# A change to a kernel

A Trainium2 kernel in raw Bass. Each change is traced through the code before it is run; then its result is given, and at the end why.

## The inputs

From the reference program:

~~~python
D_MODEL = 1024
BATCH = 1
SEQ = 256
DEPTH = 1
DA_HEADS = 8
DA_HEAD_DIM = 64
DA_V_DIM = 2 * DA_HEAD_DIM
DA_QK_W = DA_HEADS * 2 * DA_HEAD_DIM
DA_V_W = DA_HEADS * DA_V_DIM
Q_BLOCK = 128
DIL_PAIRS = ((128, 1), (512, 4), (2048, 16))
DIL_HEADS_PER_GROUP = 4
DIL_HEADS = DIL_HEADS_PER_GROUP * len(DIL_PAIRS)
DIL_HEAD_DIM = 64
DIL_W = DIL_HEADS * DIL_HEAD_DIM
DIL_OUT_W = DIL_HEADS_PER_GROUP * DIL_HEAD_DIM
N_BRANCH = 2
IN_COLS = 2 * DA_QK_W + DA_V_W + 3 * DIL_W + N_BRANCH * D_MODEL
ROPE_THETA = 500000.0
ROT_DIM = 16
D_FF = 2816
EPS = 1e-6
NEG = -1e30
N_META = 16
D_HY = 512
HY_GROUPS = 8
HY_SHORT = 3
HY_EMB = 33
HY_BANDS = (HY_EMB - 1) // 2
HY_FFN = 64
HY_TARGET = 1e-2
HY_DECAY_HI = 0.3
HY_DECAY_LO = 1.5
D_RG = 1024
RG_HEADS = 8
RG_HEAD_DIM = D_RG // RG_HEADS
RG_CONV = 4
RG_C = 8.0
PEER_HEADS = 8
N_KEYS = 128
N_EXPERTS = N_KEYS * N_KEYS
D_KEY = 256
D_HALF = D_KEY // 2
PEER_TOPK = 16
PEER_CHUNK = 16
D_IN = 3 * D_HY + 2 * D_RG + 2 * D_MODEL
def setup_inputs(seed=0):
    out = dict(first_inputs(seed))
    for name, value in second_inputs(seed + 1).items():
        if name != "x":
            out[name + "_2"] = value
    return out
def setup_inputs(seed=0):
    import zlib
    import numpy as np
    out = dict(_drawn_inputs(seed))
    spreads = {}
    factors = {'g_final_2': 8.287,
     'g_mix_2': 2.815,
     'b_gate_2': 7.675,
     'hy_conv_b_2': 2.895,
     'hy_b1_2': 2.889,
     'hy_freq_2': 8.0,
     'rg_gate_b_2': 27.47,
     'g_ffn_2': 30.728,
     'rg_conv_b_2': 6.03}
    for name, (base, spread) in spreads.items():
        noise = np.random.default_rng([zlib.crc32(name.encode()), seed]).standard_normal(out[name].shape)
        drawn = base * np.exp(spread * noise) if base else spread * noise
        out[name] = __import__('jax').numpy.asarray(drawn.astype(out[name].dtype))
    for name, factor in factors.items():
        out[name] = (out[name] * factor).astype(out[name].dtype)
    return out
~~~

## The kernel

This version passes the check below. Parts that the changes do not touch are left out, as marked.

~~~python
import math
from contextlib import ExitStack
import numpy as np
import concourse.bass as bass
from concourse import mybir
F32 = mybir.dt.float32
F32R = mybir.dt.float32r
I32 = mybir.dt.int32
U32 = mybir.dt.uint32
ALU = mybir.AluOpType
ACT = mybir.ActivationFunctionType
AX = mybir.AxisListType
P = 128
D = 1024
KT = D // P
T = 256
NM = 16
L = T + NM
FF = 2816
FT = FF // P
EPS = 1e-6
DA_H = 8
DH = 64
DIL = ((1, 64), (4, 64), (16, 64))
DIL_H = 4
# ... lines 26 to 29 left out
HY = 512
HYT = HY // P
HB = 16
FW = 64
RT = D // P
RG_C = 8.0
PH = 8
NK = 128
NA = 42
TOPK = 16
NS = 6
NW = 3
CW = 1024
SIX = ("ffn1", "qk", "va", "vd", "ffn2", "rgx", "hyena", "wq")
# ... lines 44 to 48 left out
START, N_CHUNKS = {}, 0
for _name, _n in STAGES:
    START[_name] = N_CHUNKS
    N_CHUNKS += _n
def _split_plan():
    by, hi, lo, before, slot = [], [], [], [], []
    turn, wide = 0, False
    made = {"hi": 0, "pool": 0, "dve": 0}
    for name, n in STAGES:
        for r in range(n):
# ... lines 59 to 69 left out
            turn = 3 if name in SIX and not wide else turn
# ... lines 71 to 88 left out
COL, N_COLS = {}, 0
for _name, _n in COLUMNS:
    COL[_name] = N_COLS
# ... lines 92 to 101 left out
def build(nc, x_d, meta_d, pos_d, stream_d, cols_d, w1_d, w2_d, w3_d, zt_d, decay_d, dft_d, idft_d, mask_d, sq_d, keys_d, out_d):
    with ExitStack() as ctx:
# ... lines 104 to 109 left out
        def sem(name):
            return ctx.enter_context(nc.semaphore(name))
        ring = sb("ring", [P, NS, CW])
# ... lines 113 to 115 left out
        cols = sb("cols", [P, N_COLS])
        square = sb("square", [P, 3, P])
        ident, swap, ones = square[:, 0, :], square[:, 1, :], square[:, 2, :]
# ... lines 119 to 122 left out
        small = sb("small", [P, 256])
        arena = sb("arena", [P, NK * T])
# ... lines 125 to 129 left out
        h_parts = over("h_hi", "sq", 0, [P, KT, L]), over("h_lo", "h", 0, [P, KT, L])
        VALUES_AT, MAPS_AT = 9472, 19712
        oa_parts = over("oa_parts", "arena", VALUES_AT, [P, 2, DA_H, T])
        ffn_part = over("ffn_part", "arena", VALUES_AT + 2 * DA_H * T, [P, 2, 2, T])
        merged_parts = over("merged_parts", "arena", MAPS_AT, [P, 2, KT, T])
# ... lines 135 to 137 left out
        ps = ctx.enter_context(nc.psum_tensor("ps", [P, 8, 512], F32))
# ... lines 139 to 151 left out
        def col(name, n=0):
            at = COL[name] + n
            return cols[:, at:at + 1]
# ... lines 155 to 171 left out
        zt, w1, w2, w3 = s.take(L), s.take(FW), s.take(FW), s.take(2 * HY)
        arg, turn, hdn = s.take(L), s.take(L), s.take(L)
        decay = s.take(3, 2, HY)
        kfb, ksum, kdif = s.take(2, HY), s.take(3, HY), s.take(3, HY)
        assert s.at <= HI_AT
        s = Space(arena)
        rope_c, rope_s = s.take(T), s.take(T)
        posi = s.take(T)
        ang, angq = s.take(T), s.take(T)
        silu, act = s.take(2, T), s.take(2, T)
        first = s.at
        raw, rot = s.take(2, T), s.take(2, T)
        qk = s.take(28, T)
        va, vd = s.take(2, D), s.take(2, 3 * DIL_H * DH)
        sg = s.take(16, T)
# ... lines 187 to 190 left out
        dl_p.append(Space(da_p.rearrange("p a b c -> p (a b c)")).take(3, 2, T))
        assert s.at <= HI_AT
# ... lines 193 to 198 stand in the diff
        s.take(DA_H, T)
        merged = s.take(KT, T)
        s = Space(arena)
        rgx = s.take(RT, L)
# ... lines 203 to 235 left out
        landed = [sem(f"landed{i}") for i in range(NS)]
        chunk_done = sem("chunk_done")
        hi_ready = sem("hi_ready")
        lo_pool, lo_dve = sem("lo_pool"), sem("lo_dve")
        h_hi, h_lo = sem("h_hi"), sem("h_lo")
        oa_hi, oa_lo, merged_hi, merged_lo = sem("oa_hi"), sem("oa_lo"), sem("merged_hi"), sem("merged_lo")
# ... lines 242 to 244 left out
        loaded_const = sem("loaded_const")
# ... lines 246 to 248 left out
        sq_ready, ssq_ready, std_ready = sem("sq_ready"), sem("ssq_ready"), sem("std_ready")
        rstd_ready, rstd_spread = sem("rstd_ready"), sem("rstd_spread")
# ... lines 251 to 256 stand in the diff
        rope_arg, rope_sin = sem("rope_arg"), sem("rope_sin")
        silu_ready, act_ready = sem("silu_ready"), sem("act_ready")
        act_gated, act_hi = sem("act_gated"), sem("act_hi")
        raw_copied, swapped, qk_ready = sem("raw_copied"), sem("swapped"), sem("qk_ready")
        v_copied, gate_copied = sem("v_copied"), sem("gate_copied")
# ... lines 262 to 266 left out
        sg_ready, merged_ready = sem("sg_ready"), sem("merged_ready")
# ... lines 268 to 280 left out
        N_CONST = 8
        def acc(n):
            return ps[:, n // 2, (n % 2) * T:(n % 2 + 1) * T]
# ... lines 284 to 291 left out
        def real(buf, k):
            return buf[:, k, NM:L]
        def ffn_up(base, j):
            return base + (1 if j == 0 else 3 * j)
        def ffn_down(base, j):
            return base + (3 * FT - 1 if j == FT - 1 else 3 * j + 4)
        def hi_part(c):
            if c >= START["experts"]:
# ... lines 300 to 306 stand in the diff
            return ps[:, (1, 3)[n] if n < 2 else 4 + n % 2, :]
        def squares_at(n):
            return squared if n in (0, 2, 4) else sq
        def later(n, i, step):
            return i * step + n if step else n
# ... lines 312 to 321 left out
        def i_tmp(d):
            return rgx[:, :, 0:(L if d == 0 else T)]
        def gl_tile(pe, tile, m):
            pe.wait_ge(in2_copied, 5 * RT + RT + m - 1)
            tile(START["gl"] + m, ps[:, 4 + m % 2, 0:T], lambda k: (h_parts[0][:, k, NM:L], h_parts[1][:, k, NM:L])).then_inc(chunk_done, 1)
# ... lines 327 to 336 stand in the diff
                for m in range(NS):
                    sp.wait_ge(chunk_done, i * NS + (m + 1))
                    sp.dma_start(ring[:, m, :], stream_d[bass.ds(i * NS + (NS + m), 1), :, :].rearrange("a p n -> p (a n)")).then_inc(landed[m], 16)
            for c in range(NS + whole * NS, N_CHUNKS):
                sp.wait_ge(chunk_done, c - NS + 1)
                sp.dma_start(ring[:, c % NS, :], stream_d[c]).then_inc(landed[c % NS], 16)
            for n in range(KT // 2):
                sp.wait_ge(h_ready, 2 * KT + 2 * n + 2)
# ... lines 345 to 347 left out
        def _(pool):
            def lo(c, i=0, his=0, los=0):
                if LO[c] > 1:
                    pool.wait_ge(lo_pool, later(LO[c] - 1, i, los))
                pool.wait_ge(hi_ready, later(HI[c], i, his))
                nc.gpsimd.tensor_tensor(ring_lo[:, c % NS, :], ring[:, c % NS, :], hi_part(c).bitcast(F32), ALU.subtract).then_inc(lo_pool, 1)
# ... lines 354 to 396 left out
        def _(act_e):
            steps = [0]
            def link(ins):
                steps[0] += 1
                ins.then_inc(act_step, 1)
                act_e.wait_ge(act_step, steps[0])
# ... lines 403 to 406 left out
            def squared_in(n, k, src, w=T):
                A(squares_at(n)[:, k, 0:w], src, ACT.Square).then_inc(sq_ready, 1)
# ... lines 409 to 415 left out
            def gained(n, name, half):
                for k in range(KT):
                    if k == 2:
                        root(n, T, half)
                    A(h[:, k, 0:T], acc(k), ACT.Copy, scale=col(name, k)).then_inc(gy_ready, 1)
            def scaled_hi(n, k, name):
                A(h_parts[0][:, k, NM:L], real(x, k), ACT.Copy, scale=col(name, k)).then_inc(h_hi, 1)
                squared_in(n, k, real(x, k))
            def down_squares(n, f, base):
                for b in range(KT // 2):
# ... lines 426 to 431 stand in the diff
            def hi(c, i=0, step=0):
                act_e.wait_ge(landed[c % NS], later(16 * (c // NS + 1), i, step // NS * 16))
                if BEFORE[c] is not None:
                    act_e.wait_ge(chunk_done, later(BEFORE[c] + 1, i, step))
                A(hi_part(c), ring[:, c % NS, :], ACT.Copy).then_inc(hi_ready, 1)
            todo = [0]
            def hi_to(c):
                for n in range(todo[0], c + 1):
                    if BY[n]:
                        hi(n)
                todo[0] = c + 1
            def input_hi(ready, w=T):
                for k in range(KT):
                    act_e.wait_ge(h_ready, ready + k + 1)
                    A(h_parts[0][:, k, L - w:L], h[:, k, L - w:L], ACT.Copy).then_inc(h_hi, 1)
            act_e.wait_ge(loaded_cols, 16)
# ... lines 448 to 459 stand in the diff
            act_e.dma_start(w1[0:2 * HB + 1, :], w1_d).then_inc(loaded_const, 16)
            act_e.dma_start(w2[0:FW, :], w2_d).then_inc(loaded_const, 16)
            act_e.dma_start(w3[0:FW + 1, :], w3_d).then_inc(loaded_const, 16)
            act_e.dma_start(decay, decay_d).then_inc(loaded_const, 16)
            act_e.dma_start(dft, dft_d).then_inc(loaded_const, 16)
            act_e.dma_start(idft, idft_d).then_inc(loaded_const, 16)
            def ffn(f, base):
# ... lines 467 to 491 stand in the diff
                act_e.wait_ge(x_ready, k + 1)
                scaled_hi(2, k, "g_pre_mix")
                if k == 3:
                    hi_to(START["qk"] + 4)
            hi_to(START["qk"] + 5)
            root(2, T)
# ... lines 498 to 513 stand in the diff
            hi_to(START["vd"] + 4)
            act_e.wait_ge(chunk_done, START["vd"])
            act_e.wait_ge(r_kept, 2)
            for b in range(4):
                A(va[:, b // 2, (b % 2) * 512:(b % 2 + 1) * 512], ps[:, b, :], ACT.Copy, scale=rstd_t[:, b // 2:b // 2 + 1]).then_inc(v_copied, 1)
# ... lines 519 to 562 left out
            for hd in range(DA_H):
                act_e.wait_ge(oa_ready, hd + 1)
                A(oa_parts[:, 0, hd, :], oa[:, hd, :], ACT.Copy).then_inc(oa_hi, 1)
            act_e.wait_ge(gate_copied, 2 * KT)
            A(sg[:, :, :], sg[:, :, :], ACT.Sigmoid).then_inc(sg_ready, 1)
# ... lines 568 to 574 stand in the diff
                    hi_to(START["ffn2"] + 3)
                    sqrt_table()
                act_e.wait_ge(chunk_done, START["out1"] + 2 * b + 2)
                squared_in(3, 2 * b, acc(2 * b))
                squared_in(3, 2 * b + 1, acc(2 * b + 1))
            gained(3, "g_post_mix", False)
            for k in range(KT):
                act_e.wait_ge(x_ready, KT + k + 1)
# ... lines 583 to 590 stand in the diff
            for k in range(KT):
                act_e.wait_ge(x_ready, 2 * KT + k + 1)
                squared_in(6, k, x[:, k, :], L)
                if k == 3:
                    hi_to(START["rgx"] + 4)
# ... lines 596 to 732 left out
        def _(dve):
            steps = [0]
            V = nc.vector
            def link(ins):
                steps[0] += 1
                ins.then_inc(dve_step, 1)
                dve.wait_ge(dve_step, steps[0])
# ... lines 740 to 753 left out
            def residual(n):
                inverse_root(n, T)
                for k in range(KT + 1):
# ... lines 757 to 760 left out
                    if k:
                        dve.wait_ge(dve_step, steps[0] - (k < KT))
                        V.tensor_tensor(real(x, k - 1), real(x, k - 1), h[:, k - 1, 0:T], ALU.add).then_inc(x_ready, 1)
            def scaled_lo(use, k, name):
                dve.wait_ge(h_hi, use * KT + k + 1)
                V.scalar_tensor_tensor(h_parts[1][:, k, NM:L], real(x, k), col(name, k), h_parts[0][:, k, NM:L].bitcast(F32), ALU.mult, ALU.subtract).then_inc(h_lo, 1)
            def reduce_angle(a, q):
                link(V.tensor_scalar(q, a, 1.0 / TWO_PI, ROUND, ALU.mult, ALU.add))
                link(V.tensor_scalar(q, q, -ROUND, None, ALU.add))
                link(V.scalar_tensor_tensor(a, q, -PI1, a, ALU.mult, ALU.add))
# ... lines 771 to 781 stand in the diff
                    V.tensor_tensor(h_parts[1][:, k, L - w:L], h[:, k, L - w:L], h_parts[0][:, k, L - w:L].bitcast(F32), ALU.subtract).then_inc(h_lo, 1)
            def lo(c, i=0, his=0, los=0):
                dve.wait_ge(hi_ready, later(HI[c], i, his))
# ... lines 785 to 796 stand in the diff
                dve.wait_ge(loaded_vec, 16 * 2)
                link(V.tensor_copy(ang, posi.bitcast(I32)))
                link(V.tensor_scalar(ang, ang, col("rope_inv"), None, ALU.mult))
                link(reduce_angle(ang, angq))
                link(V.scalar_tensor_tensor(angq, ang, -1.0, ang, ALU.mult, ALU.min))
                link(V.tensor_scalar(angq, angq, math.pi / 2, None, ALU.add))
                V.tensor_scalar(ang, ang, col("rope_sign"), None, ALU.mult).then_inc(rope_arg, 2)
            for n in (1, 2):
# ... lines 805 to 827 stand in the diff
                scaled_lo(1, k, "g_pre_mix")
            keep_rstd(2)
            dve.wait_ge(rope_sin, 2)
# ... lines 831 to 852 stand in the diff
                    fn = LT[m][1]
                    dve.wait_ge(flt_pe, 6 + m)
                    V.tensor_copy(kre[0:fn, m, :], ps[0:fn, 1, :]).then_inc(flt_k, 1)
                    V.tensor_copy(kim[0:fn, m, :], ps[0:fn, 2, :]).then_inc(flt_k, 1)
                if n == 25:
                    dve.wait_ge(lam_exp, 2)
# ... lines 859 to 866 left out
                    for odd in (13, 11, 9, 7, 5, 3, 1):
                        link(V.tensor_tensor(pl, pl, w2s, ALU.mult))
                        link(V.tensor_scalar(pl, pl, 1.0 / odd, None, ALU.add))
                    link(V.tensor_tensor(pl, pl, w, ALU.mult))
                    link(V.tensor_scalar(w, lam, -1.0, 0.0, ALU.mult, ALU.max))
                    link(V.scalar_tensor_tensor(pl, pl, 2.0, w, ALU.mult, ALU.add))
                    V.tensor_scalar(small[:, 160:176], pl, RG_C, None, ALU.mult).then_inc(sp_ready, 1)
# ... lines 874 to 882 stand in the diff
            for b in range(4):
                c0, cn = (b % 2) * 512, (512, 256)[b % 2]
                V.tensor_scalar(vd[:, b // 2, c0:c0 + cn], ps[:, 4 + b, 0:cn], rstd_t[:, b // 2:b // 2 + 1], None, ALU.mult).then_inc(v_copied, 1)
            def gate_scale(n):
                dve.wait_ge(chunk_done, START["gates"] + n + 1)
                V.tensor_tensor(sg[:, n, :], gate_bank(n), rstd_out[:], ALU.mult).then_inc(gate_copied, 1)
# ... lines 889 to 956 left out
            for hd in range(DA_H):
                dve.wait_ge(sub_spread, hd // 2 + 1)
                V.scalar_tensor_tensor(oa[:, hd, :], ot[:, hd, :], col("g_subln"), acc(hd), ALU.mult, ALU.mult).then_inc(oa_ready, 1)
            for hd in range(DA_H):
                dve.wait_ge(oa_hi, hd + 1)
                low_part(oa_parts, oa, hd).then_inc(oa_lo, 1)
            gate_scale(14)
# ... lines 964 to 980 stand in the diff
            keep_rstd(4)
# ... lines 982 to 985 left out
            for n in range(RT):
                dve.wait_ge(in2_copied, n + 1)
                for d in range(2):
                    w = [col("rg_conv_w_2", (4 * d + j) * RT + n) for j in range(4)]
                    dst = xc[d][:, n, :]
                    src = rgx[:, n, :] if d == 0 else rgx[:, n, NM:L]
# ... lines 992 to 1000 left out
            for n in range(12):
                dve.wait_ge(chunk_done, START["hyena"] + n + 1)
                src = hyena_bank(n)
                part = (2, 1, 0)[n // 4] * HYT + n % 4
# ... lines 1005 to 1080 left out
            for t in range(2):
                link(V.tensor_copy(tif[:, t, :, :], tiu[:, t, :, :]))
                pair = tv[:, t, :, :].rearrange("p (h c) k -> p h c k", c=2)
# ... lines 1084 to 1183 left out
        def _(pe):
            M = nc.tensor.matmul
# ... lines 1186 to 1192 left out
            def low(c, i=0, step=0):
                pe.wait_ge(lo_pool if BY[c] == "pool" else lo_dve, later(LO[c], i, step))
            def product(out, c, cols_at, parts, start, stop):
                w_hi, w_lo = hi_part(c)[:, cols_at:cols_at + P], ring_lo[:, c % NS, cols_at:cols_at + P]
                M(out, w_hi, parts[0], start=start, stop=False, skip_group_check=True)
                M(out, w_hi, parts[1], start=False, stop=False, skip_group_check=True)
                return M(out, w_lo, parts[0], start=False, stop=stop, skip_group_check=True)
            def tile(c, out, parts, ready=None):
                low(c)
                for k in range(KT):
                    if ready:
                        pe.wait_ge(ready[0], ready[1] + k + 1)
                    ins = product(out, c, k * P, parts(k), k == 0, k == KT - 1)
                return ins
            def h_real(k):
                return h_parts[0][:, k, NM:L], h_parts[1][:, k, NM:L]
            def h_all(k):
# ... lines 1210 to 1212 left out
            def sum_of(n, k, w=T):
                if n and k == 0:
                    pe.wait_ge(std_ready, n)
                pe.wait_ge(sq_ready, KT * n + k + 1)
                for t, (t0, tn) in enumerate(LT[0:2] if w == T else LT):
                    ins = M(ps[0:tn, 6, t:t + 1], squares_at(n)[:, k, t0:t0 + tn], ones[:, 0:1], start=(k == 0 and t == 0), stop=(k == KT - 1), skip_group_check=True)
                if k == KT - 1:
                    ins.then_inc(ssq_ready, 1)
            def spread_rstd(n, w=T):
                pe.wait_ge(rstd_ready, n + 1)
# ... lines 1223 to 1231 stand in the diff
                            low(c)
                        M(out, hi_part(c)[:, k * P:(k + 1) * P], parts(k)[0], start=(k == 0 and begins[m]), stop=False, skip_group_check=True)
                        M(out, ring_lo[:, c % NS, k * P:(k + 1) * P], parts(k)[0], start=False, stop=False, skip_group_check=True)
                    if n is not None and k:
# ... lines 1236 to 1264 stand in the diff
                    for t in range(KT):
# ... lines 1266 to 1293 stand in the diff
            spread_rstd(1)
            def swap_tile(n):
                pe.wait_ge(raw_copied, n + 1)
                if n >= 2:
                    pe.wait_ge(qk_ready, n - 1)
                if n == 0:
# ... lines 1300 to 1313 stand in the diff
                    if m:
                        pe.wait_ge(flt_k, 2 * m)
                    else:
                        pe.wait_ge(flt_sin, 2)
                    for d in range(2):
                        ins = M(ps[0:tn, 1 + d, :], hdn[0:FW + 1, t0:t0 + tn], w3[0:FW + 1, d * HY:(d + 1) * HY], start=True, stop=True)
                    ins.then_inc(flt_pe, 1)
                if n in (17, 20, 23):
                    m = (n - 17) // 3
                    f0, fn = LT[m]
                    pe.wait_ge(flt_k, 6 + 2 * m)
                    for d, src in ((0, ksum), (1, kdif)):
                        for k, (t0, tn) in enumerate(LT):
# ... lines 1327 to 1338 stand in the diff
                    between(m + 1)
# ... lines 1340 to 1346 stand in the diff
                for k in range(KT):
                    c = START[name] + k
                    low(c)
# ... lines 1350 to 1401 left out
            for j in range(DIL_H):
# ... lines 1403 to 1419 left out
                for n in range(6):
                    g, kt = n // 2, n % 2
                    at = (DIL_H * g + j) * DH
# ... lines 1423 to 1443 left out
            for n in range(KT):
                c = START["proj_b"] + n // 4
                ins = tile_whole(c, acc(n), lambda k: odt[:, k, :], 2, (n % 4) * 2 * P)
# ... lines 1447 to 1458 stand in the diff
            for k in range(KT - 2, KT):
                sum_of(3, k)
            spread_rstd(3)
            ffn(1, START["ffn2"])
            spread_rstd(5)
            for k in range(KT):
# ... lines 1465 to 1471 stand in the diff
            for n in range(12):
                pe.wait_ge(in2_copied, min(RT, 5 + n))
                if n >= 6:
                    pe.wait_ge(hy_conv, n - 5)
                tile(START["hyena"] + n, hyena_bank(n)[:, 0:L], h_all).then_inc(chunk_done, 1)
# ... lines 1477 to 1537 left out
            def key_scores(n):
# ... lines 1539 to 1543 left out
                    pe.wait_ge(sc_copied, 2 * (g - 1))
                for t in range(2):
# ... lines 1546 to 1552 stand in the diff
                tile(START["wq"] + n, wq_bank(n)[:, 0:T], h_real).then_inc(chunk_done, 1)
                for m in range(turned, min(turned + 2, n)):
# ... lines 1555 to 1558 left out
            def first(e, i=0, step=0):
                c = base + expert_u(e)
                low(c, i, step)
                for k in range(KT):
                    ins = product(ps[:, 4 + e % 2, 0:T], c, k * P, h_real(k), k == 0, k == KT - 1)
                ins.then_inc(chunk_done, 1)
            def second(e, begin=False, end=False, i=0, step=0):
                c = base + expert_v(e)
                low(c, i, step)
                pe.wait_ge(peer_act, later(e + 1, i, step))
                for t in range(KT):
                    ins = product(acc(t), c, t * P, (peer_part[0][:, e % 2, :], peer_part[1][:, e % 2, :]), begin and t % 2 == 0, end)
                    if end and t % 2 and t < KT - 1:
                        ins.then_inc(y_done, 1)
                ins.then_inc(chunk_done, 1)
# ... lines 1574 to 1623 left out
def _stream(i):
# ... lines 1625 to 1629 left out
    def mlp(gu, down):
        up = _by_tile(gu)
# ... lines 1632 to 1635 left out
    w2 = i["w_in_2"][0]
# ... lines 1637 to 1641 left out
    parts = (
# ... lines 1643 to 1678 left out
def _constants():
# ... lines 1680 to 1685 left out
    decay = np.exp(-t * deltas).astype(f32)
    back = decay.copy()
    back[0] = 0.0
# ... lines 1689 to 1695 left out
    for dil, half in DIL:
        seen = ((q - k) % dil == 0) & (abs(q - k) <= half * dil)
# ... lines 1698 to 1703 left out
    return {"zt": np.ascontiguousarray(z.T), "decay": _tiled(np.stack([decay, back], 1)), "dft": _tiled(dft), "idft": _tiled(idft),
            "mask": np.ascontiguousarray(np.stack(mask, 1)), "squares": np.ascontiguousarray(sq)}
# ... lines 1706 to 1728 left out
~~~

## The check

Each version is built for the chip and then run in the instruction-level simulator with its race detector on. The run must end, and the outputs must be finite and agree with the reference within bounds. A version can fail by a data race, a semaphore race, a deadlock, NaN or inf, wrong values, a read of memory that it has not written, or a refusal by the build. The simulator fills memory that was never written with NaN and refuses most reads of bytes that still belong to an earlier tile.

## Change 1, to the kernel above

~~~diff
--- before.py
+++ after.py
@@ -193,6 +193,7 @@
         odt = arena[:, 2 * T:4 * T].rearrange("p (a b) -> p a b", a=2)
         ffn_act = ffn_part[:, 0, :, :], ffn_part[:, 1, :, :]
         squared = arena[:, 7424:7424 + KT * T].rearrange("p (a b) -> p a b", a=KT)
+        warm = arena[:, 3328:3328 + T]
         eps_half, eps_full, spare = small[:, 240:241], small[:, 241:242], small[:, 242:243]
         s = Space(arena, first + 4 * T)
         oa = s.take(DA_H, T)
@@ -251,6 +252,7 @@
         sub_rstd, sub_spread = sem("sub_rstd"), sem("sub_spread")
         h_ready, x_ready = sem("h_ready"), sem("x_ready")
         y_done, gy_ready, r_kept, scaled, eps_set = sem("y_done"), sem("gy_ready"), sem("r_kept"), sem("scaled"), sem("eps_set")
+        warm_set = sem("warm_set")
         loaded_part = [sem(f"loaded_part{n}") for n in range(KT // 2)]
         flt_pe, flt_arg, flt_sin, flt_k = sem("flt_pe"), sem("flt_arg"), sem("flt_sin"), sem("flt_k")
         lam_prod, lam_sum, lam_exp = sem("lam_prod"), sem("lam_sum"), sem("lam_exp")
@@ -300,7 +302,9 @@
                 return peer_hi[:, SLOT[c], :]
             return main_hi[:, SLOT[c], :] if SLOT[c] < NW else more_hi[:, SLOT[c] - NW, :]
         def qk_bank(n):
-            return ps[:, (3, 0, 4, 5)[n % 4], :]
+            return ps[:, n - 3 if n in (4, 5) else (3, 0, 4, 5)[n % 4], :]
+        def mix_bank(n):
+            return ps[:, 4 + n % 4, 0:T]
         def rgx_bank(n):
             return ps[:, (4, 5, 0, 1)[n % 4], :]
         def wq_bank(n):
@@ -327,10 +331,9 @@
         block = ctx.enter_context(nc.Block())
         @block.sync
         def _(sp):
-            sp.dma_start(ring[:, 0, :], stream_d[0]).then_inc(landed[0], 16)
             for n in range(KT // 2):
                 sp.dma_start(x[:, 2 * n:2 * n + 2, NM:L], x_d[:, 2 * n:2 * n + 2, :]).then_inc(loaded_part[n], 16)
-            for c in range(1, NS):
+            for c in range(NS):
                 sp.dma_start(ring[:, c, :], stream_d[c]).then_inc(landed[c], 16)
             whole = (N_CHUNKS - NS) // NS
             with sp.Fori(0, whole) as i:
@@ -426,6 +429,7 @@
                     if b < KT // 2 - 1:
                         act_e.wait_ge(y_done, 3 * f + b + 1)
                     else:
+                        hi_to(base + 3 * FT + 3)
                         act_e.wait_ge(chunk_done, base + 3 * FT)
                     squared_in(n, 2 * b, acc(2 * b))
                     squared_in(n, 2 * b + 1, acc(2 * b + 1))
@@ -448,12 +452,14 @@
             act_e.wait_ge(eps_set, 2)
             sqrt_table()
             for k in range(KT):
-                if k == 2:
-                    hi_to(0)
                 if k % 2 == 0:
                     act_e.wait_ge(loaded_part[k // 2], 16)
-                scaled_hi(0, k, "g_pre_ffn1")
-            hi_to(2)
+                A(h_parts[0][:, k, NM:L], real(x, k), ACT.Copy, scale=col("g_pre_ffn1", k)).then_inc(h_hi, 1)
+            for k in range(KT):
+                if k % 4 == 0:
+                    hi_to(k // 4)
+                squared_in(0, k, real(x, k))
+            hi_to(5)
             root(0, T)
             act_e.dma_start(x[:, :, 0:NM], meta_d).then_inc(loaded_const, 16)
             act_e.dma_start(zt[0:2 * HB + 1, :], zt_d).then_inc(loaded_const, 16)
@@ -467,25 +473,35 @@
                 def one(n, buf):
                     act_e.wait_ge(scaled, n)
                     A(silu[:, buf, :], ps[:, 4 + buf, 0:T], ACT.Silu).then_inc(silu_ready, 1)
-                hi_to(base + 4)
+                def turn(m, i=0, step=0):
+                    for r in range(3 * m + 2, 3 * m + 5):
+                        hi(base + r, i, 3 * step)
+                    act_e.wait_ge(act_ready, i * 2 + (f * FT + m - 1) if step else f * FT + m - 1)
+                    one(i * 2 + (f * FT + m + 1) if step else f * FT + m + 1, m % 2)
+                if f:
+                    hi_to(base + 4)
                 one(f * FT + 1, 0)
                 hi_to(base + 7)
                 one(f * FT + 2, 1)
+                plain = 2
                 if f == 0:
                     act_e.wait_ge(rope_arg, 2)
                     A(rope_s, ang, ACT.Sin).then_inc(rope_sin, 1)
                     A(rope_c, angq, ACT.Sin).then_inc(rope_sin, 1)
-                with act_e.Fori(0, (FT - 2) // 2) as i:
-                    for m in (2, 3):
-                        for r in range(3 * m + 2, 3 * m + 5):
-                            hi(base + r, i, 6)
-                        act_e.wait_ge(act_ready, i * 2 + (f * FT + m - 1))
-                        one(i * 2 + (f * FT + m + 1), m % 2)
+                    for m in (2, 3, 4, 5):
+                        turn(m)
+                        if m % 2:
+                            act_e.wait_ge(flt_arg, m // 2)
+                            A(hdn[0:FW, :], arg[0:FW, :], ACT.Sin).then_inc(flt_sin, 1)
+                    plain = 6
+                with act_e.Fori(0, (FT - plain) // 2) as i:
+                    for m in (plain, plain + 1):
+                        turn(m, i, 2)
                 todo[0] = base + 3 * FT + 2
             ffn(0, START["ffn1"])
             act_e.dma_start(mask, mask_d).then_inc(loaded_mask, 16)
-            hi_to(START["qk"] + 3)
             sqrt_table()
+            hi_to(START["qk"] + 2)
             down_squares(1, 0, START["ffn1"])
             gained(1, "g_post_ffn1", True)
             for k in range(KT):
@@ -498,16 +514,13 @@
             def between(n):
                 if n == 0:
                     act_e.wait_ge(lam_sum, 1)
-                    A(small[:, 4:6], ps[:, 1, 0:2], ACT.Exp).then_inc(lam_exp, 1)
+                    A(small[:, 4:6], ps[:, 2, 0:2], ACT.Exp).then_inc(lam_exp, 1)
                     act_e.wait_ge(lam_e, 1)
                     A(small[:, 16:32], small[:, 32:48], ACT.Exp, scale=-1.0).then_inc(lam_exp, 1)
-                if n in (3, 6):
-                    act_e.wait_ge(flt_arg, n // 3)
-                    A(hdn[0:FW, :], arg[0:FW, :], ACT.Sin).then_inc(flt_sin, 1)
             for n in range(28):
                 act_e.wait_ge(chunk_done, START["qk"] + n + 1)
                 if n >= 2:
-                    act_e.wait_ge(qk_ready, n - 1)
+                    act_e.wait_ge(swapped, n - 1)
                 A(raw[:, n % 2, :], qk_bank(n)[:, 0:T], ACT.Copy).then_inc(raw_copied, 1)
                 hi_to(START["qk"] + n + 5)
                 between(n)
@@ -568,7 +581,7 @@
             for n in range(KT):
                 hi_to(START["proj_a"] + n + 3)
                 act_e.wait_ge(merged_ready, n + 1)
-                A(merged_parts[:, 0, n, :], merged[:, n, :], ACT.Copy).then_inc(merged_hi, 1)
+                A(merged_parts[:, 0, n, :], mix_bank(n), ACT.Copy).then_inc(merged_hi, 1)
             for b in range(KT // 2):
                 hi_to(START["out1"] + 2 * b + 4)
                 if b == KT // 2 - 1:
@@ -583,8 +596,8 @@
                 scaled_hi(4, k, "g_pre_ffn2")
             root(4, T)
             ffn(1, START["ffn2"])
-            hi_to(START["rgx"] + 3)
             sqrt_table()
+            hi_to(START["rgx"] + 2)
             down_squares(5, 1, START["ffn2"])
             gained(5, "g_post_ffn2", True)
             act_e.wait_ge(loaded_const, 16 * N_CONST)
@@ -771,11 +784,6 @@
                 link(V.scalar_tensor_tensor(a, q, -PI2, a, ALU.mult, ALU.add))
                 link(V.scalar_tensor_tensor(a, q, -PI3, a, ALU.mult, ALU.add))
                 return V.tensor_scalar(a, a, PI_IN, -PI_IN, ALU.min, ALU.max)
-            def split_gated(buf, src, split, n):
-                dve.wait_ge(act_gated, n)
-                V.tensor_copy(split[0][:, buf, :], src[:, buf, :]).then_inc(act_hi, 1)
-                dve.wait_ge(act_hi, n)
-                return V.tensor_tensor(split[1][:, buf, :], src[:, buf, :], split[0][:, buf, :].bitcast(F32), ALU.subtract)
             def input_lo(use, w=T):
                 for k in range(KT):
                     dve.wait_ge(h_hi, use * KT + k + 1)
@@ -785,12 +793,11 @@
                 V.tensor_tensor(ring_lo[:, c % NS, :], ring[:, c % NS, :], hi_part(c).bitcast(F32), ALU.subtract).then_inc(lo_dve, 1)
             def low_part(parts, whole, n):
                 return V.tensor_tensor(parts[:, 1, n, :], whole[:, n, :], parts[:, 0, n, :].bitcast(F32), ALU.subtract)
+            V.memset(warm, 1.0).then_inc(warm_set, 1)
             dve.wait_ge(loaded_cols, 16)
-            scaled_lo(0, 0, "g_pre_ffn1")
-            scaled_lo(0, 1, "g_pre_ffn1")
+            for k in range(KT):
+                scaled_lo(0, k, "g_pre_ffn1")
             lo(0)
-            for k in range(2, KT):
-                scaled_lo(0, k, "g_pre_ffn1")
             lo(1)
             keep_rstd(0)
             def rope_angles():
@@ -805,23 +812,40 @@
                 V.tensor_tensor(small[:, n - 1:n], col(f"lambda_q{n}"), col(f"lambda_k{n}"), ALU.mult).then_inc(lam_prod, 1)
             lam = cols[:, COL["rg_lambda_2"]:COL["rg_lambda_2"] + 16]
             V.scalar_tensor_tensor(small[:, 32:48], lam, -1.0, lam, ALU.mult, ALU.max).then_inc(lam_e, 1)
+            def filter_angle(layer):
+                dve.wait_ge(flt_pe, layer + 1)
+                b, at = COL[("hy_b1_2", "hy_b2_2")[layer]], COL["hy_freq_2"] + layer
+                link(V.tensor_scalar(arg[0:FW, :], ps[0:FW, 7, 0:L], cols[0:FW, b:b + 1], cols[0:FW, at:at + 1], ALU.add, ALU.mult))
+                reduce_angle(arg[0:FW, :], turn[0:FW, :]).then_inc(flt_arg, 1)
             def ffn(f, base):
                 def one(n, done, buf):
                     dve.wait_ge(chunk_done, done)
                     both = ps[:, 4 + buf, :].rearrange("p (a t) -> p a t", a=2)
+                    up = ps[:, 4 + buf, T:2 * T]
                     V.tensor_tensor(both, both, rstd_out[:].unsqueeze(1).to_broadcast([P, 2, T]), ALU.mult).then_inc(scaled, 1)
                     dve.wait_ge(silu_ready, n)
-                    V.tensor_tensor(act[:, buf, :], silu[:, buf, :], ps[:, 4 + buf, T:2 * T], ALU.mult).then_inc(act_gated, 1)
-                    split_gated(buf, act, ffn_act, n).then_inc(act_ready, 1)
+                    V.tensor_tensor(up, silu[:, buf, :], up, ALU.mult).then_inc(act_gated, 1)
+                    dve.wait_ge(act_gated, n)
+                    V.tensor_copy(ffn_act[0][:, buf, :], up).then_inc(act_hi, 1)
+                    dve.wait_ge(act_hi, n)
+                    V.tensor_tensor(ffn_act[1][:, buf, :], up, ffn_act[0][:, buf, :].bitcast(F32), ALU.subtract).then_inc(act_ready, 1)
+                def turn_of(m, i=0, step=0):
+                    lo(base + 3 * m + 1, i, 3 * step, step)
+                    one(i * 2 + (f * FT + m + 1) if step else f * FT + m + 1, i * 6 + (base + 3 * m + 1) if step else base + 3 * m + 1, m % 2)
                 one(f * FT + 1, base + 2, 0)
                 lo(base + 4)
                 one(f * FT + 2, base + 4, 1)
+                plain = 2
                 if f == 0:
                     rope_angles()
-                with dve.Fori(0, (FT - 2) // 2) as i:
-                    for m in (2, 3):
-                        lo(base + 3 * m + 1, i, 6, 2)
-                        one(i * 2 + (f * FT + m + 1), i * 6 + (base + 3 * m + 1), m % 2)
+                    for m in (2, 3, 4, 5):
+                        turn_of(m)
+                        if m % 2 == 0:
+                            filter_angle(m // 2 - 1)
+                    plain = 6
+                with dve.Fori(0, (FT - plain) // 2) as i:
+                    for m in (plain, plain + 1):
+                        turn_of(m, i, 2)
             ffn(0, START["ffn1"])
             residual(1)
             for k in range(KT):
@@ -831,22 +855,16 @@
             link(V.tensor_tensor(rope_s, rope_s, rstd_out[:], ALU.mult))
             link(V.tensor_tensor(rope_c, rope_c, rstd_out[:], ALU.mult))
             def between(n):
-                if n in (1, 4):
-                    layer = n // 3
-                    if n == 1:
-                        dve.wait_ge(loaded_const, 16 * N_CONST)
-                    dve.wait_ge(flt_pe, layer + 1)
-                    b, at = COL[("hy_b1_2", "hy_b2_2")[layer]], COL["hy_freq_2"] + layer
-                    link(V.tensor_scalar(arg[0:FW, :], ps[0:FW, 1, 0:L], cols[0:FW, b:b + 1], cols[0:FW, at:at + 1], ALU.add, ALU.mult))
-                    reduce_angle(arg[0:FW, :], turn[0:FW, :]).then_inc(flt_arg, 1)
                 if n in (7, 10, 13):
                     m = (n - 7) // 3
                     tn = LT[m][1]
+                    dve.wait_ge(loaded_const, 16 * N_CONST)
                     dve.wait_ge(flt_pe, 3 + m)
-                    for d in range(2):
-                        link(V.tensor_tensor(kfb[0:tn, d, :], ps[0:tn, 1 + d, :], decay[0:tn, m, d, :], ALU.mult))
-                    V.tensor_tensor(ksum[0:tn, m, :], kfb[0:tn, 0, :], kfb[0:tn, 1, :], ALU.add).then_inc(flt_k, 1)
-                    V.tensor_tensor(kdif[0:tn, m, :], kfb[0:tn, 0, :], kfb[0:tn, 1, :], ALU.subtract).then_inc(flt_k, 1)
+                    back = ps[0:tn, 2, :]
+                    link(V.tensor_tensor(kfb[0:tn, 0, :], ps[0:tn, 1, :], decay[0:tn, m, 0, :], ALU.mult))
+                    link(V.tensor_tensor(back, back, decay[0:tn, m, 1, :], ALU.mult))
+                    V.tensor_tensor(ksum[0:tn, m, :], kfb[0:tn, 0, :], back, ALU.add).then_inc(flt_k, 1)
+                    V.tensor_tensor(kdif[0:tn, m, :], kfb[0:tn, 0, :], back, ALU.subtract).then_inc(flt_k, 1)
                     dve.wait_ge(flt_k, 2 * m + 2)
                 if n in (16, 19, 22):
                     m = (n - 16) // 3
@@ -874,9 +892,10 @@
                     V.tensor_scalar(small[:, 176:192], pl, -RG_C, None, ALU.mult).then_inc(sp_ready, 1)
             for n in range(28):
                 dve.wait_ge(swapped, n + 1)
-                link(V.tensor_tensor(rot[:, 0, :], ps[:, 6 + n % 2, 0:T], rope_s, ALU.mult))
-                link(V.tensor_tensor(rot[:, 1, :], raw[:, n % 2, :], rope_c, ALU.mult))
-                V.tensor_tensor(qk[:, n, :], rot[:, 0, :], rot[:, 1, :], ALU.add).then_inc(qk_ready, 1)
+                straight = qk_bank(n)[:, 0:T]
+                link(V.tensor_tensor(straight, straight, rope_c, ALU.mult))
+                link(V.tensor_tensor(rot[:, n % 2, :], ps[:, 6 + n % 2, 0:T], rope_s, ALU.mult))
+                V.tensor_tensor(qk[:, n, :], rot[:, n % 2, :], straight, ALU.add).then_inc(qk_ready, 1)
                 dve.wait_ge(qk_ready, n + 1)
                 between(n)
             dve.wait_ge(chunk_done, START["gates"])
@@ -964,17 +983,18 @@
             gate_scale(15)
             dve.wait_ge(sg_ready, 1)
             dve.wait_ge(chunk_done, START["proj_a"])
+            def merged_low(n):
+                dve.wait_ge(merged_hi, n + 1)
+                V.tensor_tensor(merged_parts[:, 1, n, :], mix_bank(n), merged_parts[:, 0, n, :].bitcast(F32), ALU.subtract).then_inc(merged_lo, 1)
+            for n in range(KT):
+                link(V.tensor_tensor(merged[:, n, :], acc(n), sg[:, 8 + n, :], ALU.mult))
             for n in range(KT):
                 dve.wait_ge(chunk_done, START["proj_a"] + n + 1)
-                link(V.tensor_tensor(rot[:, 0, :], acc(n), sg[:, 8 + n, :], ALU.mult))
-                link(V.tensor_tensor(rot[:, 1, :], ps[:, 4 + n % 2, 0:T], sg[:, n, :], ALU.mult))
-                V.tensor_tensor(merged[:, n, :], rot[:, 0, :], rot[:, 1, :], ALU.add).then_inc(merged_ready, 1)
-                dve.wait_ge(merged_ready, n + 1)
+                link(V.tensor_tensor(mix_bank(n), mix_bank(n), sg[:, n, :], ALU.mult))
+                V.tensor_tensor(mix_bank(n), merged[:, n, :], mix_bank(n), ALU.add).then_inc(merged_ready, 1)
                 if n:
-                    dve.wait_ge(merged_hi, n)
-                    low_part(merged_parts, merged, n - 1).then_inc(merged_lo, 1)
-            dve.wait_ge(merged_hi, KT)
-            low_part(merged_parts, merged, KT - 1).then_inc(merged_lo, 1)
+                    merged_low(n - 1)
+            merged_low(KT - 1)
             residual(3)
             for k in range(KT):
                 scaled_lo(2, k, "g_pre_ffn2")
@@ -1223,9 +1243,9 @@
                 for t, (t0, tn) in enumerate(LT[0:2] if w == T else LT):
                     ins = spread(ps[:, 7, t0:t0 + tn], rstd_t[0:tn, t:t + 1], tn)
                 ins.then_inc(rstd_spread, 1)
-            def opening(first, outs, begins, parts, times, n=None):
+            def opening(first, outs, begins, parts, hi_sem, lo_sem, seen, n=None):
                 for k in range(KT):
-                    pe.wait_ge(h_hi, times * KT + k + 1)
+                    pe.wait_ge(hi_sem, seen + k + 1)
                     for m, out in enumerate(outs):
                         c = first + m
                         if k == 0:
@@ -1236,29 +1256,31 @@
                         sum_of(n, k - 1)
                 if n is not None:
                     sum_of(n, KT - 1)
-                for pair in (0, 2):
+                for pair in range(0, len(outs), 2):
                     for k in range(KT):
-                        pe.wait_ge(h_lo, times * KT + k + 1)
+                        pe.wait_ge(lo_sem, seen + k + 1)
                         for m in (pair, pair + 1):
                             ins = M(outs[m], hi_part(first + m)[:, k * P:(k + 1) * P], parts(k)[1], start=False, stop=(k == KT - 1), skip_group_check=True)
                             if k == KT - 1:
                                 ins.then_inc(chunk_done, 1)
                     if n is not None and pair == 0:
                         spread_rstd(n)
+            pe.wait_ge(warm_set, 1)
+            for _ in range(12):
+                M(ps[:, 7, 0:T], warm[:, 0:P], warm, start=True, stop=True)
             pe.wait_ge(loaded_vec, 16 * 2)
             def ffn(f, base):
+                def half(j, buf, part, i=0, step=0):
+                    c = ffn_up(base, j) - 1 + part
+                    low(c, i, step)
+                    for k in range(KT):
+                        if j == 0 and part == 0:
+                            pe.wait_ge(h_lo, k + 1)
+                        ins = product(ps[:, 4 + buf, part * T:(part + 1) * T], c, k * P, h_real(k), k == 0, k == KT - 1)
+                    ins.then_inc(chunk_done, 1)
                 def first(j, buf, i=0, step=0):
-                    for half in range(2):
-                        c = ffn_up(base, j) - 1 + half
-                        low(c, i, step)
-                        for k in range(KT):
-                            if j == 0 and half == 0:
-                                pe.wait_ge(h_lo, k + 1)
-                            ins = product(ps[:, 4 + buf, half * T:(half + 1) * T], c, k * P, h_real(k), k == 0, k == KT - 1)
-                        ins.then_inc(chunk_done, 1)
-                        if j == 0 and half == 0:
-                            for k in range(KT):
-                                sum_of(0, k)
+                    half(j, buf, 0, i, step)
+                    half(j, buf, 1, i, step)
                 def second(j, buf, begin, end, i=0, step=0):
                     c = ffn_down(base, j)
                     low(c, i, step)
@@ -1266,28 +1288,46 @@
                         ins = product(acc(t), c, t * P, (ffn_act[0][:, buf, :], ffn_act[1][:, buf, :]), begin and t % 2 == 0, end)
                         if end and t % 2 and t < KT - 1:
                             ins.then_inc(y_done, 1)
-                        if end and t in (4, 6):
-                            sum_of(4 * f + 1, t - 4)
-                            sum_of(4 * f + 1, t - 3)
+                        if end and t == 6:
+                            sum_of(4 * f + 1, 0)
+                            sum_of(4 * f + 1, 1)
                     ins.then_inc(chunk_done, 1)
                     if end:
-                        for k in range(4, KT):
+                        for k in range(2, KT):
                             sum_of(4 * f + 1, k)
+                def turn(m, i=0, step=0):
+                    pe.wait_ge(act_ready, i * 2 + (f * FT + m - 1) if step else f * FT + m - 1)
+                    first(m, m % 2, i, 2 * step)
+                    pe.wait_ge(act_ready, i * 2 + (f * FT + m) if step else f * FT + m)
+                    second(m - 1, (m - 1) % 2, False, False, i, step)
                 if f == 0:
-                    first(0, 0)
+                    half(0, 0, 0)
+                    half(0, 0, 1)
+                    for k in range(KT):
+                        sum_of(0, k)
+                    half(1, 1, 0)
                     spread_rstd(0)
-                    first(1, 1)
+                    half(1, 1, 1)
                 else:
                     pe.wait_ge(gy_ready, 2 * KT)
-                    opening(base, [ps[:, 4 + m // 2, m % 2 * T:(m % 2 + 1) * T] for m in range(4)], (True, False, True, False), h_real, 2, 4)
+                    opening(base, [ps[:, 4 + m // 2, m % 2 * T:(m % 2 + 1) * T] for m in range(4)], (True, False, True, False), h_real, h_hi, h_lo, 2 * KT, 4)
                 pe.wait_ge(act_ready, f * FT + 1)
                 second(0, 0, True, False)
-                with pe.Fori(0, (FT - 2) // 2) as i:
-                    for m in (2, 3):
-                        pe.wait_ge(act_ready, i * 2 + (f * FT + m - 1))
-                        first(m, m % 2, i, 4)
-                        pe.wait_ge(act_ready, i * 2 + (f * FT + m))
-                        second(m - 1, (m - 1) % 2, False, False, i, 2)
+                plain = 2
+                if f == 0:
+                    turn(2)
+                    pe.wait_ge(loaded_const, 16 * N_CONST)
+                    pe.wait_ge(r_kept, 1)
+                    M(ps[0:FW, 7, 0:L], w1[0:2 * HB + 1, :], zt[0:2 * HB + 1, :], start=True, stop=True).then_inc(flt_pe, 1)
+                    turn(3)
+                    turn(4)
+                    pe.wait_ge(flt_sin, 1)
+                    M(ps[0:FW, 7, 0:L], w2[0:FW, :], hdn[0:FW, :], start=True, stop=True).then_inc(flt_pe, 1)
+                    turn(5)
+                    plain = 6
+                with pe.Fori(0, (FT - plain) // 2) as i:
+                    for m in (plain, plain + 1):
+                        turn(m, i, 2)
                 pe.wait_ge(act_ready, f * FT + FT)
                 second(FT - 1, (FT - 1) % 2, False, True)
             ffn(0, START["ffn1"])
@@ -1300,14 +1340,9 @@
                     pe.wait_ge(r_kept, 2)
                 M(ps[:, 6 + n % 2, 0:T], swap, raw[:, n % 2, :], start=True, stop=True).then_inc(swapped, 1)
             def between(n):
-                if n == 2:
-                    pe.wait_ge(loaded_const, 16 * N_CONST)
+                if n == 8:
                     pe.wait_ge(iota_ready, 1)
-                    pe.wait_ge(lam_exp, 1)
-                    M(ps[0:FW, 1, 0:L], w1[0:2 * HB + 1, :], zt[0:2 * HB + 1, :], start=True, stop=True).then_inc(flt_pe, 1)
-                if n == 5:
-                    pe.wait_ge(flt_sin, 1)
-                    M(ps[0:FW, 1, 0:L], w2[0:FW, :], hdn[0:FW, :], start=True, stop=True).then_inc(flt_pe, 1)
+                    pe.wait_ge(qk_ready, 6)
                 if n in (8, 11, 14):
                     m = (n - 8) // 3
                     t0, tn = LT[m]
@@ -1327,12 +1362,15 @@
                             ins = M(ps[0:fn, 1 + d, :], dft[0:tn, k, d, f0:f0 + fn], src[0:tn, k, :], start=(k == 0), stop=(k == 2))
                     ins.then_inc(flt_pe, 1)
             pe.wait_ge(gy_ready, KT)
-            opening(START["qk"], [qk_bank(m)[:, 0:T] for m in range(4)], (True,) * 4, h_real, 1, 2)
+            opening(START["qk"], [qk_bank(m)[:, 0:T] for m in range(4)], (True,) * 4, h_real, h_hi, h_lo, KT, 2)
             pe.wait_ge(lam_prod, 2)
-            M(ps[:, 1, 0:2], ones, small[:, 0:2], start=True, stop=True).then_inc(lam_sum, 1)
+            M(ps[:, 2, 0:2], ones, small[:, 0:2], start=True, stop=True).then_inc(lam_sum, 1)
             turned = 0
             for n in range(4, 28):
-                pe.wait_ge(raw_copied, n - 3)
+                if n == 5:
+                    pe.wait_ge(lam_exp, 1)
+                elif n > 5:
+                    pe.wait_ge(qk_ready, n - 3 if n in (6, 7) or n > 9 else n - 7)
                 tile(START["qk"] + n, qk_bank(n)[:, 0:T], h_real).then_inc(chunk_done, 1)
                 for m in range(turned, min(turned + 2, n)):
                     swap_tile(m)
@@ -1340,7 +1378,7 @@
                     turned = m + 1
             swap_tile(27)
             pe.wait_ge(flt_k, 12)
-            pe.wait_ge(raw_copied, 26)
+            pe.wait_ge(qk_ready, 26)
             for name, width, b0 in (("va", D, 0), ("vd", 3 * DIL_H * DH, 4)):
                 if b0:
                     pe.wait_ge(qk_ready, 28)
@@ -1447,12 +1485,17 @@
                 if n % 4 == 3:
                     ins.then_inc(chunk_done, 1)
             for n in range(KT):
-                if n >= 2:
-                    pe.wait_ge(merged_ready, n - 1)
-                tile(START["proj_a"] + n, ps[:, 4 + n % 2, 0:T], lambda k: (oa_parts[:, 0, k, :], oa_parts[:, 1, k, :]), (oa_lo, 0) if n == 0 else None).then_inc(chunk_done, 1)
-            pe.wait_ge(merged_ready, KT)
-            for n in range(KT):
-                tile(START["out1"] + n, acc(n), lambda k: (merged_parts[:, 0, k, :], merged_parts[:, 1, k, :]), (merged_lo, 0) if n == 0 else None).then_inc(chunk_done, 1)
+                if n >= 4:
+                    pe.wait_ge(merged_lo, n - 3)
+                elif n == 2:
+                    pe.wait_ge(gate_copied, 16)
+                tile(START["proj_a"] + n, mix_bank(n), lambda k: (oa_parts[:, 0, k, :], oa_parts[:, 1, k, :]), (oa_lo, 0) if n == 0 else None).then_inc(chunk_done, 1)
+            def merged_of(k):
+                return merged_parts[:, 0, k, :], merged_parts[:, 1, k, :]
+            pe.wait_ge(merged_ready, 1)
+            opening(START["out1"], [acc(0), acc(1)], (True, False), merged_of, merged_hi, merged_lo, 0)
+            for n in range(2, KT):
+                tile(START["out1"] + n, acc(n), merged_of).then_inc(chunk_done, 1)
                 if n % 2 and n > 1:
                     sum_of(3, n - 3)
                     sum_of(3, n - 2)
@@ -1465,7 +1508,7 @@
                 sum_of(6, k, L)
             pe.wait_ge(x_ready, 3 * KT)
             spread_rstd(6, L)
-            opening(START["rgx"], [rgx_bank(m)[:, 0:L] for m in range(4)], (True,) * 4, h_all, 3)
+            opening(START["rgx"], [rgx_bank(m)[:, 0:L] for m in range(4)], (True,) * 4, h_all, h_hi, h_lo, 3 * KT)
             for n in range(4, RT):
                 pe.wait_ge(in2_copied, n - 3)
                 tile(START["rgx"] + n, rgx_bank(n)[:, 0:L], h_all).then_inc(chunk_done, 1)
@@ -1546,7 +1589,7 @@
                     ins = M(ps[:, 2 * t + g % 2, (n % 4) * P:(n % 4 + 1) * P], pq[:, n, t * P:(t + 1) * P], keys[:, n, :], start=True, stop=True)
                     if n % 4 == 3:
                         ins.then_inc(sc_out, 1)
-            opening(START["wq"], [wq_bank(m)[:, 0:T] for m in range(4)], (True,) * 4, h_real, 4)
+            opening(START["wq"], [wq_bank(m)[:, 0:T] for m in range(4)], (True,) * 4, h_real, h_hi, h_lo, 4 * KT)
             turned = 0
             for n in range(4, 16):
                 pe.wait_ge(pq_copied, n - 1)
~~~

### Trace

1. Diff in order.
   - Views and semaphores: `warm` (arena 3328:3584) and `warm_set`.
   - Banks: `qk_bank` sends n=4,5 to banks 1,2; `mix_bank` uses banks 4 to 7.
   - SP: x parts load before ring slot 0.
   - ACT: `down_squares` gains a `hi_to`; start reordered; `ffn` gains `turn` and the filter Sin; lam Exp reads bank 2; raw waits on `swapped`; merged_hi reads PSUM.
   - DVE: `split_gated` removed, gating in PSUM, `filter_angle` inside ffn1, in-place rope, PSUM `back`, new merge order.
   - PE: `opening` takes semaphores and a base, 12 warm matmuls, `half`, filter matmuls in bank 7, new qk, proj_a and out1 waits.

2. `warm`. Arena offsets: rope_c to angq 0–1280, silu/act to 2304, raw to 2816, rot to 3328, so `warm` lies on qk[0]. DVE's first instruction fills it, PE waits `warm_set` 1, and qk[0] is written only after swaps PE issues later. Bank 7 next takes `spread_rstd(0)` on the same engine. Every byte read was written.

3. Start. Each ring slot has its own `landed` semaphore, so reordering SP is harmless. ACT issues eight h_hi, then hi(0), four squares, hi(1), four squares, then hi(2..5), then root. Does root wait on something that needs root? hi(5) comes earlier than before. PE runs chunks 0 and 1, the sums, and chunk 2 before `spread_rstd(0)`, so a slot wait up to chunk 2 is met without root. BEFORE is left out. DVE's eight `scaled_lo` need only h_hi, then lo(0) and lo(1) follow. No cycle in the printed lines.

4. ffn gating in PSUM. `up` is ps[4+buf, T:2T]. The product has one PSUM input and an fp32 PSUM output, as the Trainium skill's PSUM page requires. It waits `silu_ready`, so ACT has left the bank; the copy waits `act_gated`, the subtract waits `act_hi`, and the subtract raises `act_ready`. PE rewrites the bank for m after `act_ready` m-1, which is tile m-2. `ffn_act[buf]` is rewritten after chunk_done 3m+1, past down chunk 3m-2. Ordered.

5. Loop arithmetic. With plain=6, `Fori(0, 8)` runs m=6,7. hi step 6, lo steps 6 and 2, PE steps 4 and 2 equal the old constants. First trip, m=6: DVE waits chunk_done 19, and PE's first(6) ends chunk 18. Last trip, i=7, m=7 is tile 21: 14+22 = 36 against chunks 0..63, since 7·6+22=64. That agrees. For f=1 plain stays 2 and counts carry f*FT.

6. Filter in ffn1.
   - After turn(2) PE waits `loaded_const` (eight DMAs, all issued by ACT before ffn) and `r_kept` 1, so DVE has finished with bank 7; it raises flt_pe 1.
   - DVE after turn_of(2) waits that, needing second(1), chunk 7, whose lo is issued at the start of turn_of(2). flt_arg 1 follows.
   - ACT after turn(3) raises flt_sin 1, needing DVE's turn 3, which sits after filter_angle(0). PE's turn(3) does not need flt_sin 1.
   - PE after turn(4) waits flt_sin 1, giving flt_pe 2; DVE after turn_of(4) gives flt_arg 2; ACT after turn(5) rewrites hdn, after PE's read.
   No cycle, and bank 7 alternates under waits.

7. Do arg, turn and hdn overlap a buffer live in ffn1? Their Space start is left out. They sit together, 3·272=816 columns, between w3 and decay, both already loaded during ffn1. Only a buffer inside that gap could collide. ffn_part (1024) and squared (2048) do not fit, and silu would force w3 onto rope. Row FW of hdn is filled in unprinted lines; `iota_ready` now guards only the [0:FW+1] read. A fill of just row 64 would leave the Sin rows alone, and no printed line says more. In DVE's `filter_angle`, `turn` is still the tensor, since the function in that engine is `turn_of`.

8. qk banks. n=0..9 gives 3,0,4,5,1,2,4,5,3,0. Waits: n=5 lam_exp 1 (bank 2's lam read); n=6 qk_ready 3 (tile 2); n=7, 4 (tile 3); n=8, 1 (tile 0); n=9, 2 (tile 1); n=10, 7 (tile 6); n=27, 24 (tile 23). All exact. Swaps done before tile 10 number nine, so 7 is reachable. Bank 1 at n=4 is free after `gy_ready` KT. PE's between(8) waits qk_ready 6, freeing banks 1 and 2; swaps 0..7 are issued by then. va waits qk_ready 26 (banks 3, 0) and flt_k 12.

9. In-place rope. DVE writes `straight` after swapped n+1, itself after raw_copied n+1, so ACT's read is over. raw[n%2] is now read only by the swap, and ACT waits swapped n-1, which covers swap n-2. Links order the two products before the sum, and qk_ready n+1 protects rot. `back`: one PSUM input per op, linked; PE rewrites bank 2 after flt_k 2m. flt_pe 3 at n=7 matches two filter layers plus one.

10. proj_a. Tile n≥4 waits merged_lo n-3, covering merged_low(n-4), itself after ACT's read of that bank. Tile 4 needs merged_low(0), issued in DVE's n=1 trip; tile 7 needs merged_low(3), in n=4. No cycle. Banks 6 and 7 (n=2,3) wait gate_copied 16, DVE's last gate; ACT's earlier reads precede oa_hi, which precedes the oa_lo wait of tile 0. gate_bank is left out. The preloop reads acc after all of proj_b, and writes merged (arena 7424–9472), clear of oa_parts at 9472.

11. out1 opening. `merged_ready` 1 follows the linked preloop, so bank 0 is free. Begins (True, False): acc(0) clears the bank, and acc(1)'s first matmul then overwrites on clear bits, as the PSUM rules of the Trainium skill state. `range(0, 2, 2)` covers one pair; both chunk_done come at the end. ACT's hi for out1+0..2 is issued by n=7, and its later hi waits need nothing PE still awaits. sum_of(3) enters bank 6 only after merged_lo 8. The other openings pass KT, 2·KT, 3·KT and 4·KT, matching the old `times`.

12. down_squares. y_done 1..3 feed squares 0..5 before the new `hi_to`. PE now sums only 0 and 1 inside t==6, so chunk_done 66 needs no later square; squares 6 and 7 follow. Closed.

13. Remaining doubt lies in unprinted lines: another caller of `split_gated`, the hdn fill, BEFORE. No printed line gives a fault. The riskiest new access is the filter matmul into bank 7 during ffn1, closed by `pe.wait_ge(r_kept, 1)` and the flt_pe, flt_arg, flt_sin chain. The forecast is a pass.

Verdict before the run: it passes the check (chance of passing: 77 in 100).

### Result

The version passed the check.

## Why change 1 passed

A near version deadlocked:

~~~text
DeadlockException: Deadlock detected!
simulate(): machine quiescent with 10 timeline(s) still parked — deadlock:
  Core 0: PE waits for DVE, DVE waits for PE.
  The program has branches, so an instruction said to be still to come may never run.
  Core 0: PE is stuck at I-6039 (EventSemaphore, just before kernel.py:1217): qk_ready (Sem162) is 0 and must be >= 1. DVE I-2949 (TensorTensor, kernel.py:898) would add 1, but comes 2 instructions after I-2945, where DVE is stuck; 27 more instructions would add to it.
[cut]
~~~

From that version to this one:

~~~diff
--- before.py
+++ after.py
@@ -303,5 +303,5 @@
             return main_hi[:, SLOT[c], :] if SLOT[c] < NW else more_hi[:, SLOT[c] - NW, :]
         def qk_bank(n):
-            return ps[:, (3, 0, 4, 5)[n % 4], :]
+            return ps[:, n - 3 if n in (4, 5) else (3, 0, 4, 5)[n % 4], :]
         def mix_bank(n):
             return ps[:, 4 + n % 4, 0:T]
@@ -515,5 +515,5 @@
                 if n == 0:
                     act_e.wait_ge(lam_sum, 1)
-                    A(small[:, 4:6], ps[:, 1, 0:2], ACT.Exp).then_inc(lam_exp, 1)
+                    A(small[:, 4:6], ps[:, 2, 0:2], ACT.Exp).then_inc(lam_exp, 1)
                     act_e.wait_ge(lam_e, 1)
                     A(small[:, 16:32], small[:, 32:48], ACT.Exp, scale=-1.0).then_inc(lam_exp, 1)
@@ -1343,5 +1343,5 @@
                 if n == 8:
                     pe.wait_ge(iota_ready, 1)
-                    pe.wait_ge(lam_exp, 1)
+                    pe.wait_ge(qk_ready, 6)
                 if n in (8, 11, 14):
                     m = (n - 8) // 3
@@ -1365,8 +1365,11 @@
             opening(START["qk"], [qk_bank(m)[:, 0:T] for m in range(4)], (True,) * 4, h_real, h_hi, h_lo, KT, 2)
             pe.wait_ge(lam_prod, 2)
-            M(ps[:, 1, 0:2], ones, small[:, 0:2], start=True, stop=True).then_inc(lam_sum, 1)
+            M(ps[:, 2, 0:2], ones, small[:, 0:2], start=True, stop=True).then_inc(lam_sum, 1)
             turned = 0
             for n in range(4, 28):
-                pe.wait_ge(qk_ready, n - 3)
+                if n == 5:
+                    pe.wait_ge(lam_exp, 1)
+                elif n > 5:
+                    pe.wait_ge(qk_ready, n - 3 if n in (6, 7) or n > 9 else n - 7)
                 tile(START["qk"] + n, qk_bank(n)[:, 0:T], h_real).then_inc(chunk_done, 1)
                 for m in range(turned, min(turned + 2, n)):
~~~

The easiest place to break was the qk loop on PE, which must reuse banks while the rotation of earlier tiles is still unfinished. DVE's `qk_ready` depends on `dve.wait_ge(swapped, n + 1)`, and PE issues the swaps only after `tile(...)` in the same trip.

The near version ran `pe.wait_ge(qk_ready, n - 3)` from n=4. At n=4 that needs 1, while no swap had been issued. The message shows this: PE stuck with `qk_ready` 0 and needing 1, and DVE stuck before the add. DVE's own wait is not named; likely it is `swapped` 1.

The passing version sends tiles 4 and 5 to banks 1 and 2. Tile 4 has no wait and tile 5 only `lam_exp` 1, so swaps 0 to 3 are issued before n=6 asks for `qk_ready` 3. Moving the lambda sum to bank 2 leaves bank 1 free for tile 4. `pe.wait_ge(qk_ready, 6)` in `between(8)` keeps the filter matmuls off banks 1 and 2 until tiles 4 and 5 are rotated.

The rule comes from the code: PE's queue must issue a producer before a wait that depends on it. The message confirms it.

On a chip. No chip run of this version is shown, and a pass in the simulator leaves that open.

The trace in hindsight. The forecast was right. Step 8 decided it: the bank order and waits recount correctly, and nine swaps precede tile 10. It tested reachability there and for `between(8)`, not at n=6 and 7, where four swaps suffice for 3 and 4.

Step 5 is false in "14+22 = 36": on the last trip the DVE tile count is 14+8=22, and its chunk wait is 42+22=64.

Step 3 left BEFORE open and step 7 rested partly on left-out placements and the unseen hdn fill. The simulator's pass settles those doubts for the simulator only.

To carry over. When an in-order engine's wait is moved to a later consumer's semaphore, check on the first trip that the instructions feeding that consumer are already issued on the waiting engine.
